# Expert result stores moved from the Pool DMA queue to the Activation queue in the MoE tile loop

A Trainium2 kernel in raw Bass, reviewed for correctness before it was run.

## The reference

~~~python
import jax, jax.numpy as jnp
from jax import lax
import numpy as np
D_MODEL = 1024
BATCH = 1
SEQ = 256
DEPTH = 2
GRID_W = 64
CTX_LEN = 256
FOURIER_GROUPS = 4
FOURIER_GROUP_DIM = 128
FOURIER_DIM = FOURIER_GROUPS * FOURIER_GROUP_DIM
MLA_HEADS = 8
MLA_NOPE = 64
MLA_ROPE = 32
MLA_QK = MLA_NOPE + MLA_ROPE
MLA_V = 64
MLA_Q_LORA = 384
MLA_KV_LORA = 256
MLA_SCALE = MLA_QK ** -0.5
ROPE_PAIRS = MLA_ROPE // 4
ROPE_BASE = 10000.0
Q_BLOCK = 128
RWKV_HEADS = 8
RWKV_HEAD = 64
RWKV_DIM = RWKV_HEADS * RWKV_HEAD
DECAY_LORA = 64
AAA_LORA = 64
GATE_LORA = 128
RWKV_IN = 3 * RWKV_DIM + DECAY_LORA + AAA_LORA + GATE_LORA
GN_EPS = 64e-5
N_BRANCHES = 3
IN_SIZES = (FOURIER_DIM, MLA_Q_LORA, MLA_KV_LORA, MLA_ROPE, RWKV_IN, D_MODEL, D_MODEL, D_MODEL)
IN_DIM = FOURIER_DIM + MLA_Q_LORA + MLA_KV_LORA + MLA_ROPE + RWKV_IN + N_BRANCHES * D_MODEL
N_EXPERTS = 16
N_GROUPS = 4
EXPERTS_PER_GROUP = N_EXPERTS // N_GROUPS
GROUP_SCORE_TOPK = 2
TOP_K = 2
EXPERT_FF = 512
SHARED_FF = 512
NORM_EPS = 1e-6
kernel_name = "hybrid_fourier_mla_rwkv7_moe_dit"
F32 = jnp.float32
def rmsnorm(x, g):
    xf = x.astype(F32)
    return (xf * lax.rsqrt(jnp.mean(xf * xf, axis=-1, keepdims=True) + NORM_EPS)).astype(x.dtype) * g
def split_cols(p, sizes):
    return jnp.split(p, np.cumsum(sizes)[:-1].tolist(), axis=-1)
def axial_rope_tables(row, col):
    inv = ROPE_BASE ** (-jnp.arange(ROPE_PAIRS, dtype=F32) / ROPE_PAIRS)
    ang = jnp.stack([row, col], axis=-1).astype(F32)[..., None] * inv
    return jnp.cos(ang), jnp.sin(ang)
def rope_2d(x, cos, sin):
    xr = x.reshape(x.shape[:-1] + (2, 2, ROPE_PAIRS))
    x1, x2 = xr[..., 0, :], xr[..., 1, :]
    c, s = cos[None, :, None], sin[None, :, None]
    out = jnp.stack([x1 * c - x2 * s, x2 * c + x1 * s], axis=-2)
    return out.reshape(x.shape).astype(x.dtype)
def fourier_mix(p):
    B, T, _ = p.shape
    z = p.astype(F32).reshape(B, T, FOURIER_GROUPS, FOURIER_GROUP_DIM)
    f = jnp.fft.fft2(z, axes=(1, 3), norm="ortho").real
    return f.reshape(B, T, FOURIER_DIM).astype(p.dtype)
def mla_project(c_q, c_kv, k_r, q_norm_g, kv_norm_g, w_uq, w_ukv, cos=None, sin=None):
    B, T, _ = c_q.shape
    q = (rmsnorm(c_q, q_norm_g) @ w_uq).reshape(B, T, MLA_HEADS, MLA_QK)
    kv = (rmsnorm(c_kv, kv_norm_g) @ w_ukv).reshape(B, T, MLA_HEADS, MLA_NOPE + MLA_V)
    q_nope, q_rope = q[..., :MLA_NOPE], q[..., MLA_NOPE:]
    k_nope, v = kv[..., :MLA_NOPE], kv[..., MLA_NOPE:]
    k_rope = k_r[:, :, None, :]
    if cos is not None:
        q_rope = rope_2d(q_rope, cos, sin)
        k_rope = rope_2d(k_rope, cos, sin)
    q = jnp.concatenate([q_nope, q_rope], axis=-1)
    k = jnp.concatenate([k_nope, jnp.broadcast_to(k_rope, (B, T, MLA_HEADS, MLA_ROPE))], axis=-1)
    return q, k, v
def attend(q, k, v):
    s = jnp.einsum('bqhd,bkhd->bhqk', q, k).astype(F32) * MLA_SCALE
    p = jax.nn.softmax(s, axis=-1).astype(v.dtype)
    return jnp.einsum('bhqk,bkhd->bqhd', p, v)
def latent_attention(q, k_lat, v_lat, k_ctx, v_ctx):
    B, T, H, _ = q.shape
    k = jnp.concatenate([k_lat, k_ctx], axis=1)
    v = jnp.concatenate([v_lat, v_ctx], axis=1)
    qb = q.reshape(B, T // Q_BLOCK, Q_BLOCK, H, MLA_QK).transpose(1, 0, 2, 3, 4)
    o = lax.map(lambda qi: attend(qi, k, v), qb)
    return o.transpose(1, 0, 2, 3, 4).reshape(B, T, H * MLA_V)
def centred_shift(p):
    pad = jnp.pad(p, ((0, 0), (1, 1), (0, 0)))
    return 0.5 * (pad[:, :-2] + pad[:, 2:])
def wkv_scan(r, w, k, v, a, b, S0, reverse):
    xs = tuple(jnp.moveaxis(t, 1, 0) for t in (r, w, k, v, a, b))
    def step(S, inp):
        rt, wt, kt, vt, at, bt = inp
        sa = jnp.einsum('bhvk,bhk->bhv', S, at)
        S = S * wt[:, :, None, :] + sa[..., None] * bt[:, :, None, :] + vt[..., None] * kt[:, :, None, :]
        return S, jnp.einsum('bhvk,bhk->bhv', S, rt)
    S_fin, ys = lax.scan(step, S0, xs, reverse=reverse)
    return S_fin, jnp.moveaxis(ys, 0, 1)
def rwkv_mix(p, S0, mu, w0, w_up, a0, a_up, g_up, k_k, k_a, r_k, gn_g, gn_b):
    B, T, _ = p.shape
    H, N = RWKV_HEADS, RWKV_HEAD
    xs = (p + (centred_shift(p) - p) * mu).astype(F32)
    r, k, v, xw, xa, xg = split_cols(xs, (RWKV_DIM, RWKV_DIM, RWKV_DIM, DECAY_LORA, AAA_LORA, GATE_LORA))
    g = jax.nn.sigmoid(xg) @ g_up
    rh, vh = r.reshape(B, T, H, N), v.reshape(B, T, H, N)
    kk = (k * k_k).reshape(B, T, H, N)
    kk = kk * lax.rsqrt(jnp.sum(kk * kk, axis=-1, keepdims=True) + 1e-12)
    ys, bonuses, finals = [], [], []
    for d in range(2):
        w = -jax.nn.softplus(-(w0[d] + jnp.tanh(xw) @ w_up[d])) - 0.5
        decay = jnp.exp(-jnp.exp(w)).reshape(B, T, H, N)
        a = jax.nn.sigmoid(a0[d] + xa @ a_up[d]).reshape(B, T, H, N)
        kd = k.reshape(B, T, H, N) * (1.0 + (a - 1.0) * k_a.reshape(H, N))
        s_fin, yd = wkv_scan(rh, decay, kd, vh, -kk, kk * a, S0[d], reverse=(d == 1))
        ys.append(yd)
        bonuses.append(jnp.sum(rh * kd * r_k, axis=-1, keepdims=True) * vh)
        finals.append(s_fin)
    y = ys[0] + ys[1]
    mean = jnp.mean(y, axis=-1, keepdims=True)
    var = jnp.mean(jnp.square(y - mean), axis=-1, keepdims=True)
    y = ((y - mean) * lax.rsqrt(var + GN_EPS)).reshape(B, T, RWKV_DIM) * gn_g + gn_b
    y = (y + (bonuses[0] + bonuses[1]).reshape(B, T, RWKV_DIM)) * g
    return y.astype(p.dtype), jnp.stack(finals)
def merge_branches(fa, attn, rw, ga, gb, gc, w_a, w_b, w_c, w_out):
    merged = (jax.nn.sigmoid(ga) * (fa @ w_a) + jax.nn.sigmoid(gb) * (attn @ w_b)
              + jax.nn.sigmoid(gc) * (rw @ w_c))
    return merged @ w_out
def moe(h, router_w, router_b, w_gate, w_up, w_down, sw_gate, sw_up, sw_down):
    T = h.shape[0]
    scores = jax.nn.sigmoid((h @ router_w).astype(F32))
    sel = (scores + router_b.astype(F32)).reshape(T, N_GROUPS, EXPERTS_PER_GROUP)
    group_score = lax.top_k(sel, GROUP_SCORE_TOPK)[0].sum(-1)
    best = jnp.argmax(group_score, axis=-1)
    in_group = jax.nn.one_hot(best, N_GROUPS, dtype=F32)[..., None] > 0
    masked = jnp.where(in_group, sel, -jnp.inf).reshape(T, N_EXPERTS)
    _, idx = lax.top_k(masked, TOP_K)
    wts = jnp.take_along_axis(scores, idx, axis=-1)
    wts = wts / jnp.sum(wts, axis=-1, keepdims=True)
    combine = jnp.einsum('tk,tke->te', wts, jax.nn.one_hot(idx, N_EXPERTS, dtype=F32)).astype(h.dtype)
    y = (jax.nn.silu(h @ sw_gate) * (h @ sw_up)) @ sw_down
    for gi in range(N_GROUPS):
        e = slice(gi * EXPERTS_PER_GROUP, (gi + 1) * EXPERTS_PER_GROUP)
        hg = jnp.einsum('td,edf->tef', h, w_gate[e])
        hu = jnp.einsum('td,edf->tef', h, w_up[e])
        y = y + jnp.einsum('tef,efd->td', jax.nn.silu(hg) * hu * combine[:, e, None], w_down[e])
    return y
def setup_inputs(seed: int = 0) -> dict:
    key = jax.random.key(seed)
    ks = iter(jax.random.split(key, 40))
    def nrm(shape, scale):
        return jax.random.normal(next(ks), shape, F32) * scale
    def gain(shape):
        return 1.0 + nrm(shape, 0.01)
    D, L = D_MODEL, DEPTH
    return {
        "x": nrm((BATCH, SEQ, D), 1.0),
        "c": nrm((BATCH, D), 1.0),
        "ctx": nrm((BATCH, CTX_LEN, D), 1.0),
        "c_ctx": nrm((D,), 1.0),
        "w_ada": nrm((L, D, 6 * D), 0.5 * D ** -0.5),
        "b_ada": nrm((L, 6 * D), 0.01),
        "norm1_g": gain((L, D)),
        "norm2_g": gain((L, D)),
        "w_in": nrm((L, D, IN_DIM), D ** -0.5),
        "q_norm_g": gain((L, MLA_Q_LORA)),
        "kv_norm_g": gain((L, MLA_KV_LORA)),
        "w_uq": nrm((L, MLA_Q_LORA, MLA_HEADS * MLA_QK), MLA_Q_LORA ** -0.5),
        "w_ukv": nrm((L, MLA_KV_LORA, MLA_HEADS * (MLA_NOPE + MLA_V)), MLA_KV_LORA ** -0.5),
        "rwkv_mu": jax.random.uniform(next(ks), (L, RWKV_IN), F32),
        "rwkv_w0": nrm((L, 2, RWKV_DIM), 1.0),
        "rwkv_w_up": nrm((L, 2, DECAY_LORA, RWKV_DIM), 0.1 * DECAY_LORA ** -0.5),
        "rwkv_a0": nrm((L, 2, RWKV_DIM), 0.5),
        "rwkv_a_up": nrm((L, 2, AAA_LORA, RWKV_DIM), AAA_LORA ** -0.5),
        "rwkv_g_up": nrm((L, GATE_LORA, RWKV_DIM), GATE_LORA ** -0.5),
        "rwkv_k_k": 0.85 + nrm((L, RWKV_DIM), 0.05),
        "rwkv_k_a": 1.0 + nrm((L, RWKV_DIM), 0.05),
        "rwkv_r_k": nrm((L, RWKV_HEADS, RWKV_HEAD), 0.1),
        "rwkv_gn_g": gain((L, RWKV_DIM)),
        "rwkv_gn_b": nrm((L, RWKV_DIM), 0.01),
        "w_proj_a": nrm((L, FOURIER_DIM, D), FOURIER_DIM ** -0.5),
        "w_proj_b": nrm((L, MLA_HEADS * MLA_V, D), (MLA_HEADS * MLA_V) ** -0.5),
        "w_proj_c": nrm((L, RWKV_DIM, D), RWKV_DIM ** -0.5),
        "w_out": nrm((L, D, D), D ** -0.5),
        "router_w": nrm((D, N_EXPERTS), D ** -0.5),
        "router_b": nrm((N_EXPERTS,), 0.01),
        "exp_w_gate": nrm((L, N_EXPERTS, D, EXPERT_FF), D ** -0.5),
        "exp_w_up": nrm((L, N_EXPERTS, D, EXPERT_FF), D ** -0.5),
        "exp_w_down": nrm((L, N_EXPERTS, EXPERT_FF, D), EXPERT_FF ** -0.5),
        "sh_w_gate": nrm((L, D, SHARED_FF), D ** -0.5),
        "sh_w_up": nrm((L, D, SHARED_FF), D ** -0.5),
        "sh_w_down": nrm((L, SHARED_FF, D), SHARED_FF ** -0.5),
        "final_norm_g": gain((D,)),
    }
def reference(x, c, ctx, c_ctx, w_ada, b_ada, norm1_g, norm2_g, w_in, q_norm_g, kv_norm_g, w_uq, w_ukv,
              rwkv_mu, rwkv_w0, rwkv_w_up, rwkv_a0, rwkv_a_up, rwkv_g_up, rwkv_k_k, rwkv_k_a, rwkv_r_k,
              rwkv_gn_g, rwkv_gn_b, w_proj_a, w_proj_b, w_proj_c, w_out, router_w, router_b,
              exp_w_gate, exp_w_up, exp_w_down, sh_w_gate, sh_w_up, sh_w_down, final_norm_g):
    B, T, D = x.shape
    rows = T // GRID_W
    row = jnp.repeat(jnp.arange(rows), GRID_W)
    col = jnp.tile(jnp.arange(GRID_W), rows)
    cos, sin = axial_rope_tables(row, col)
    zero_state = jnp.zeros((2, B, RWKV_HEADS, RWKV_HEAD, RWKV_HEAD), F32)
    for l in range(DEPTH):
        last = l == DEPTH - 1
        mod_lat = (jax.nn.silu(c) @ w_ada[l] + b_ada[l])[:, None, :]
        mod_ctx = (jax.nn.silu(c_ctx) @ w_ada[l] + b_ada[l])[None, None, :]
        sh1, sc1, g1, sh2, sc2, g2 = jnp.split(mod_lat, 6, axis=-1)
        csh1, csc1, cg1, csh2, csc2, cg2 = jnp.split(mod_ctx, 6, axis=-1)
        h_lat = rmsnorm(x, norm1_g[l]) * (1.0 + sc1) + sh1
        h_ctx = rmsnorm(ctx, norm1_g[l]) * (1.0 + csc1) + csh1
        pf_l, pq_l, pkv_l, pkr_l, pr_l, ga_l, gb_l, gc_l = split_cols(h_lat @ w_in[l], IN_SIZES)
        pf_c, pq_c, pkv_c, pkr_c, pr_c, ga_c, gb_c, gc_c = split_cols(h_ctx @ w_in[l], IN_SIZES)
        q_l, k_l, v_l = mla_project(pq_l, pkv_l, pkr_l, q_norm_g[l], kv_norm_g[l], w_uq[l], w_ukv[l], cos, sin)
        q_c, k_c, v_c = mla_project(pq_c, pkv_c, pkr_c, q_norm_g[l], kv_norm_g[l], w_uq[l], w_ukv[l])
        attn_lat = latent_attention(q_l, k_l, v_l, k_c, v_c)
        rw = (rwkv_mu[l], rwkv_w0[l], rwkv_w_up[l], rwkv_a0[l], rwkv_a_up[l], rwkv_g_up[l],
              rwkv_k_k[l], rwkv_k_a[l], rwkv_r_k[l], rwkv_gn_g[l], rwkv_gn_b[l])
        y_ctx, s_ctx = rwkv_mix(pr_c, zero_state, *rw)
        y_lat, _ = rwkv_mix(pr_l, s_ctx, *rw)
        out_lat = merge_branches(fourier_mix(pf_l), attn_lat, y_lat, ga_l, gb_l, gc_l,
                                 w_proj_a[l], w_proj_b[l], w_proj_c[l], w_out[l])
        x = x + g1 * out_lat
        moe_w = (router_w, router_b, exp_w_gate[l], exp_w_up[l], exp_w_down[l],
                 sh_w_gate[l], sh_w_up[l], sh_w_down[l])
        m_lat = rmsnorm(x, norm2_g[l]) * (1.0 + sc2) + sh2
        x = x + g2 * moe(m_lat.reshape(B * T, D), *moe_w).reshape(B, T, D)
        if not last:
            attn_ctx = attend(q_c, k_c, v_c).reshape(B, CTX_LEN, MLA_HEADS * MLA_V)
            out_ctx = merge_branches(fourier_mix(pf_c), attn_ctx, y_ctx, ga_c, gb_c, gc_c,
                                     w_proj_a[l], w_proj_b[l], w_proj_c[l], w_out[l])
            ctx = ctx + cg1 * out_ctx
            m_ctx = rmsnorm(ctx, norm2_g[l]) * (1.0 + csc2) + csh2
            ctx = ctx + cg2 * moe(m_ctx.reshape(B * CTX_LEN, D), *moe_w).reshape(B, CTX_LEN, D)
    return rmsnorm(x, final_norm_g)
_drawn_inputs = setup_inputs
def setup_inputs(seed=0):
    import zlib
    import numpy as np
    out = dict(_drawn_inputs(seed))
    spreads = {}
    factors = {'norm1_g': 4.141,
     'q_norm_g': 8.0,
     'kv_norm_g': 8.0,
     'rwkv_w_up': 8.0,
     'rwkv_k_k': 4.017,
     'rwkv_gn_g': 33.91,
     'rwkv_gn_b': 25.24,
     'final_norm_g': 29.107,
     'norm2_g': 3.555}
    for name, (base, spread) in spreads.items():
        noise = np.random.default_rng([zlib.crc32(name.encode()), seed]).standard_normal(out[name].shape)
        drawn = base * np.exp(spread * noise) if base else spread * noise
        out[name] = __import__('jax').numpy.asarray(drawn.astype(out[name].dtype))
    for name, factor in factors.items():
        out[name] = (out[name] * factor).astype(out[name].dtype)
    return out
~~~

## The kernel before

This version passed the check below.

Parts that the change does not touch are left out, as marked.

~~~python
from contextlib import ExitStack
import math
import numpy as np
import concourse.bass as bass
from concourse import mybir
F32 = mybir.dt.float32
ALU = mybir.AluOpType
ACT = mybir.ActivationFunctionType
AX_X = mybir.AxisListType.X
P = 128
D = 1024
KD = D // P
DEPTH = 2
SEQ, CTX = 256, 256
T = SEQ + CTX
GRID_W = 64
FG, FGD = 4, 128
HEADS, NOPE, ROPE, VD = 8, 64, 32, 64
QK = NOPE + ROPE
QL, KVL = 384, 256
SCALE = QK ** -0.5
RH, RN = 8, 64
RD = RH * RN
RJ = RD // P
RIN = 3 * RD + 64 + 64 + 128
RT = RIN // P
NE, NG, EPG, FF = 16, 4, 4, 512
FK = FF // P
EPS = 1e-6
GN_EPS = 64e-5
DECAY = math.exp(-0.5)
CH = 64
NCH = SEQ // CH
GROUP = 32
TILE_ROWS = [3 * GROUP, 2 * GROUP]
TILES = [(T * 2 // TILE_ROWS[0] + NE + 1) // 2 * 2, SEQ * 2 // TILE_ROWS[1] + NE]
NTAB = max(TILES)
ZEROS = 256
LEVELS = [2, 4, 8, 16, 32]
C_F, C_Q = 0, 512
C_KV = C_Q + QL
C_R = C_KV + KVL + ROPE
C_G = C_R + RIN
IN_DIM = C_G + 3 * D
VEC = {}
# ... lines 46 to 50 left out
NVEC = _n
CON = {}
# ... lines 53 to 59 left out
NCON = _n
NDFT = 2 * FGD + 4 * SEQ
HW = 3 * QK + 2 * NOPE
NSLOT = 3
N_ADA = 12
L_F, L_Q, L_KV, L_DFT, L_UKV, L_R, L_K, L_V, L_WAG, L_LORA = range(N_ADA, N_ADA + 10)
L_MERGE = L_LORA + 1
L_OUT = L_MERGE + 12
L_EXP = L_OUT + 2
PER_LAYER = L_EXP + 3
assert N_ADA % NSLOT == 0 and L_EXP % NSLOT == 0 and PER_LAYER % NSLOT == 0
ROUNDS = PER_LAYER // NSLOT
def build(nc, xT, cT, vec, fng, rb, rw, w_ada, w_in, headw, w_ukv, lora, w_a, w_b, w_c, w_out,
          eg, eu, ed, sg, su, sd, con, dft, out):
    xg = nc.dram_tensor("expert_rows", [(NTAB + 1) * P, D], F32).ap()
    width = [T, SEQ]
    with ExitStack() as ctx:
        def sb(name, shape):
            return ctx.enter_context(nc.sbuf_tensor(name, shape, F32))
        sems = {}
        def sem(name):
            if name not in sems:
                sems[name] = ctx.enter_context(nc.semaphore(name))
            return sems[name]
        ps = ctx.enter_context(nc.psum_tensor("ps", [P, 8, 512], F32))
        X = sb("X", [P, KD, T])
        H = sb("H", [P, KD, T])
# ... lines 87 to 99 left out
        WORK = 28928
        SETS = NSLOT * 4096
        memory = sb("memory", [P, SETS + WORK])
        W = memory[:, 0:SETS].rearrange("p (s n) -> p s n", s=NSLOT)
        work = memory[:, SETS:]
        zeros = work[:, WORK - ZEROS:]
        pos = ctx.enter_context(nc.sbuf_tensor("pos", [P, 2 * T // P], mybir.dt.int32))
        tile_expert = ctx.enter_context(nc.sbuf_tensor("tile_expert", [P, NTAB], mybir.dt.int32))
        tile_pairs = ctx.enter_context(nc.sbuf_tensor("tile_pairs", [P, DEPTH], mybir.dt.int32))
# ... lines 109 to 115 left out
        FO, AO, Y = place(0, 4), place(2048, 4), place(4096, 4)
        GX, WA = place(6144, 1), place(6656, 1)
        TOP = 7168
        ROW = place(TOP, 3)
        CP = place(TOP + 1536, KD, 32)
        RS = place(TOP, 2)
        FZ, FA = place(TOP, 4), place(TOP + 2048, 2)
        CQ, CKV = place(TOP + 3072, 3), place(TOP + 4608, 2)
        KR, VT = place(TOP + 5632, 1), place(TOP + 6144, 4)
        SQ, RQ = place(TOP + 8192, 5), place(TOP + 10752, 2)
        RP = place(TOP + 11776, 2)
        Qh, Kh, Pb, PT = (place(TOP + 12800 + 1024 * n, 2) for n in range(4))
        Vh, WH = place(TOP + 16896, 2, 256), place(TOP + 17408, 2, HW)
        R, V, KK = (place(TOP + 2048 * n, 4) for n in range(3))
        B = [place(TOP + 2048 * (3 + d), 4) for d in range(2)]
        K1 = place(TOP + 2048 * 5, 4)
        KDs = [place(TOP + 2048 * 6, 4), K1]
        LW = [place(TOP + 2048 * (7 + d), 4) for d in range(2)]
        SCR = TOP + 2048 * 9
        PP = work[:, SCR:SCR + 2 * 2 * 258].rearrange("p (b s n) -> p b s n", b=2, s=2)
        TS = place(SCR + 1032, 2)
        DA = place(SCR, 2)
# ... lines 138 to 150 left out
        XX = [[quads(inv[d][:, 256 * p:256 * p + 512], 2) for d in range(2)] for p in range(2)]
        MV = [[raw[d][:, 256 * p:256 * p + 512] for d in range(2)] for p in range(2)]
        ER = [[quads(piece(2), 2) for d in range(2)] for p in range(2)]
        BK = [[piece(2) for d in range(2)] for p in range(2)]
        TWICE = {"XT": [[quads(inv[d][:, 512 * p:512 * p + 256]) for d in range(2)] for p in range(2)],
# ... lines 156 to 162 left out
        ONCE = {"X": [quads(inv[d][:, 256:512]) for d in range(2)], "M": [quads(raw[d][:, 256:512]) for d in range(2)],
# ... lines 164 to 168 left out
        BTS = [ONCE[name] for name in ("bE2", "bKk", "bE2", "bKk", "MT")]
        M, SG = place(TOP, 8), place(TOP + 4096, 2)
        TM = place(TOP + 5120, 1)
        W2 = work[:, 0:SETS].rearrange("p (s n) -> p s n", s=NSLOT)
        sets = [W, W2]
        MT_ = place(SETS, 4, D)
        YT = MT_
        HS = place(SETS + 4096, 4)
        XG, YG = place(SETS + 6144, 2, D), place(SETS + 8192, 2, D)
        XGT = place(SETS + 10240, KD, P)
        SIL, HID, HIDT = (place(SETS + 11264 + 512 * n, 1) for n in range(3))
        RO = SETS + 12800
        rt = [work[:, RO + 128 * n:RO + 128 * n + 128] for n in range(10)]
        small16 = [work[:, RO + 1280 + 16 * n:RO + 1296 + 16 * n] for n in range(8)]
        TAB = work[:, RO + 1408:RO + 1408 + NTAB * NE]
# ... lines 184 to 190 left out
        PH = {"act": 0, "dve": 0, "pool": 0, "pe": 0}
# ... lines 192 to 227 left out
        STEPS = 2 * NCH
# ... lines 229 to 247 left out
        def _(sp):
# ... lines 249 to 260 left out
            for l in range(DEPTH):
                def ada(g):
                    return rows(w_ada[l, :, bass.ds(g * 512, 512)], KD), KD, 512
                for s in range(NSLOT):
                    its = pairs_before + 1
# ... lines 266 to 281 left out
                with sp.Fori(1, HEADS // 2) as i:
                    for b in range(2):
                        sp.wait_ge(sem(f"heads_made{b}"), l * (HEADS // 2) + i)
                        sp.dma_start(WH[:, b, :], headw[l, bass.ds(2 * i + b, 1), :, :].rearrange("h p n -> p (h n)"))\
                            .then_inc(sem(f"headw_loaded{b}"), 16)
                load(l, L_K, rows(w_in[l, :, C_R + 512:C_R + 1024], KD), KD, 512, "fourier_ready", sum(four[:l + 1]))
# ... lines 288 to 290 left out
                def gate(b, g):
                    return rows(w_in[l, :, bass.ds(C_G + b * D + g * 512, 512)], KD), KD, 512
                def proj(b, g):
                    return rows((w_a, w_b, w_c)[b][l, :, bass.ds(g * 512, 512)], 4), 4, 512
                if l == 0:
                    sp.wait_ge(sem("constants_set"), 4)
                    for at in range(0, D, ZEROS):
                        sp.dma_start(xg[:, at:at + ZEROS].rearrange("(n p) c -> p n c", p=P),
                                     zeros.unsqueeze(1).broadcast_to([P, NTAB + 1, ZEROS])).then_inc(sem("rows_zeroed"), 16)
                load(l, L_MERGE, *gate(0, 0), "scan_over", l + 1)
# ... lines 301 to 317 left out
                sp.wait_ge(sem("rows_placed"), 16 * sum(2 * n for n in nqt[:l + 1]))
                tr = TILE_ROWS[l]
                def token_rows(j, b):
                    sp.dma_start(XG[0:tr, b, :], xg[bass.ds(j * tr, tr), :]).then_inc(sem(f"rows_loaded{b}"), 16)
                token_rows(0, 0)
                sp.wait_ge(sem("up_ready"), FK * (l + 1))
                pairs = pair_count(sp, l)
                with sp.Fori(0, pairs) as i:
                    it = pairs_before + i
                    for b in range(2):
                        e = sp.value_load(tile_expert[0:1, bass.ds(2 * i + b, 1)], min_val=0, max_val=NE - 1)
                        sp.wait_ge(sem(f"tile_up{b}"), it + 1)
                        for n, src in ((0, eg), (1, eu)):
                            sp.dma_start(sets[b][:, n, :].rearrange("p (k n) -> p k n", k=KD),
                                         rows(src[l, bass.ds(e, 1), :, :].rearrange("e d f -> (e d) f"), KD))\
                                .then_inc(sem(f"tile_loaded{n}{b}"), 16)
                        sp.wait_ge(sem(f"rows_turned{1 - b}"), it + 1 + b + (l if b else 0))
                        token_rows(2 * i + b + 1, 1 - b)
                        if b == 0:
                            sp.wait_ge(sem("down_ready"), KD * (l + 1))
                        sp.wait_ge(sem(f"tile_down{b}"), it + 1)
                        sp.dma_start(sets[b][:, 2, :].rearrange("p (k n) -> p k n", k=FK),
                                     rows(ed[l, bass.ds(e, 1), :, :].rearrange("e f d -> (e f) d"), FK))\
                            .then_inc(sem(f"tile_loaded2{b}"), 16)
                pairs_before = pairs_before + pairs
# ... lines 343 to 346 left out
        def _(pe):
# ... lines 348 to 365 left out
            for l in range(DEPTH):
# ... lines 367 to 675 left out
                pe.wait_ge(sem("down_added"), KD * (l + 1))
                tr = TILE_ROWS[l]
                groups = tr // GROUP
                def turn_rows(b):
                    for k in range(KD):
                        ins = pe.transpose(ps[:, k // 4, (k % 4) * P:(k % 4) * P + tr], XG[0:tr, b, k * P:k * P + P],
                                           ident[0:tr, 0:tr])
                    return ins.then_inc(sem(f"rows_turned{b}"), 1)
                pe.wait_ge(sem("route_ready"), l + 1)
# ... lines 685 to 687 left out
                with pe.Fori(0, pairs) as i:
                    it = pairs_before + i
                    for b in range(2):
                        jt = 2 * it + b
                        pe.wait_ge(sem("rows_copied"), 2 * jt + 2 * l + 2)
                        pe.wait_ge(sem(f"tile_loaded0{b}"), 16 * (it + 1))
                        pe.wait_ge(sem(f"tile_loaded1{b}"), 16 * (it + 1))
                        for g in range(groups):
                            for k in range(KD):
                                for c in range(4):
                                    cc = slice(GROUP * c, GROUP * c + GROUP)
                                    out_ = ps[cc, 2 + g // 2, (g % 2) * 256:(g % 2) * 256 + 256]
                                    ins = mm(out_.rearrange("p (x n) -> p x n", x=2),
                                             XGT[:, k, g * GROUP:g * GROUP + GROUP],
                                             sets[b][:, 0:2, k * 512 + c * P:k * 512 + c * P + P],
                                             start=(k == 0), stop=(k == KD - 1))
                        ins.then_inc(sem(f"tile_up{b}"), 1)
                        wait_apart(pe, f"rows_loaded{1 - b}", 16 * (it + 1 + b + (l if b else 0)))
                        turn_rows(1 - b)
                        pe.wait_ge(sem("tile_hidden"), jt + 1)
                        for g in range(groups):
                            ins = pe.transpose(ps[:, 4, g * P:g * P + P], HID[:, 0, g * P:g * P + P], ident)
                        ins.then_inc(sem("hidden_turned"), 1)
                        pe.wait_ge(sem("hidden_copied"), jt + 1)
                        pe.wait_ge(sem(f"tile_loaded2{b}"), 16 * (it + 1))
                        pe.wait_ge(sem("result_copied"), 2 * jt + 2)
                        for g in range(groups):
                            last = g == groups - 1
                            at = 0 if last else g * 256
                            for k in range(FK):
                                for c in range(4):
                                    cc = slice(GROUP * c, GROUP * c + GROUP)
                                    ins = mm(ps[cc, 6 if last else 5, at:at + 256],
                                             HIDT[:, 0, g * P + k * GROUP:g * P + k * GROUP + GROUP],
                                             sets[b][:, 2, k * D + c * 256:k * D + c * 256 + 256],
                                             start=(k == 0), stop=(k == FK - 1))
# ... lines 724 to 735 left out
        def _(act):
# ... lines 737 to 761 left out
            for l in range(DEPTH):
# ... lines 763 to 865 left out
                def correct(k):
                    N = l * STEPS + k
# ... lines 868 to 875 left out
                    decays(0, d)
                    decays_before(0, d)
                    growths(0, d)
                for k in range(STEPS):
                    N = l * STEPS + k
                    more = k + 1 < STEPS
                    turns(k)
                    if k:
                        correct(k - 1)
                    for n in range(len(LEVELS)):
                        for d in range(2):
                            act.wait_ge(sem("joined"), level(N, n, d))
                            act.copy(flat(ONCE["P"][d]), part(d, 3, 0)).then_inc(sem("joined_copied"), 1)
                        if more and n == 0:
                            log_decays(k + 1)
                        if more and n == 2:
                            decays(k + 1, 0)
                        if more and n == 3:
                            decays_before(k + 1, 0)
                            growths(k + 1, 0)
                            decays(k + 1, 1)
                            decays_before(k + 1, 1)
                            growths(k + 1, 1)
                correct(STEPS - 1)
                handover("act", act, act.copy(dummy[:, 1:2], epst[:, 0:1]))
                for j in range(RJ):
                    act.wait_ge(sem("head_vars"), RJ * l + j + 1)
                    rsqrt(B[0][:, j, :], ps[:, 4 * (j % 2) + 3, :], RN, 2).then_inc(sem("head_rstd"), 1)
                handover("act", act, act.copy(dummy[:, 1:2], epst[:, 0:1]))
                act.preload_act_table_set("sigmoid_and_others")
                for o in range(24 * l, 24 * l + 24):
                    act.wait_ge(sem("merge_gate"), o + 1)
                    if o - 24 * l >= 2:
                        act.wait_ge(sem("merged"), o - 1)
                    act.activation(SG[:, o % 2, 0:w], ps[:, 2 * (o % 4), 0:w], ACT.Sigmoid).then_inc(sem("merge_sigmoid"), 1)
                act.preload_act_table_set("natural_log_exp_and_others")
                handover("act", act, act.copy(dummy[:, 1:2], epst[:, 0:1]))
                handover("act", act, act.copy(dummy[:, 1:2], epst[:, 0:1]))
                norm(w, l, 1)
                nt = w // P
                act.wait_ge(sem("router_ready"), l + 1)
                act.activation(rt[0][:, 0:nt * NE], ps[:, 7, 0:nt * NE], ACT.Sigmoid).then_inc(sem("router_scores"), 1)
                for t in range(nt):
                    at = sum(nqt[:l]) + t
                    act.wait_ge(sem("tokens_turned"), at + 1)
                    for half in range(2):
                        act.copy(MT_[:, t, 512 * half:512 * half + 512], ps[:, 2 * (t % 2) + half, :])\
                           .then_inc(sem("tokens_copied"), 1)
                act.preload_act_table_set("silu_and_others")
                for j in range(FK):
                    act.wait_ge(sem("gate_ready"), FK * l + j + 1)
                    act.activation(HS[:, j, 0:w], ps[:, 2 * (j % 2), 0:w], ACT.Silu).then_inc(sem("gate_silu"), 1)
                tr = TILE_ROWS[l]
                groups = tr // GROUP
                gates = ps[:, 2:4, :].rearrange("p b (g x n) -> p (b g) x n", g=2, x=2)[:, 0:groups, 0, :]
                three = lambda x: x[:, 0, 0:groups * P].rearrange("p (g n) -> p g n", n=P)
                def copy_rows(b, count):
                    act.wait_ge(sem(f"rows_turned{b}"), count)
                    act.copy(XGT[:, 0:4, 0:tr], ps[:, 0, :].rearrange("p (k n) -> p k n", n=P)[:, :, 0:tr])\
                       .then_inc(sem("rows_copied"), 1)
                act.wait_ge(sem("route_ready"), l + 1)
                pairs = pair_count(act, l)
                copy_rows(0, pairs_before + l + 2)
                with act.Fori(0, pairs) as i:
                    it = pairs_before + i
                    for b in range(2):
                        jt = 2 * it + b
                        act.wait_ge(sem(f"tile_up{b}"), it + 2)
                        act.activation(three(SIL), gates, ACT.Silu).then_inc(sem("tile_silu"), 1)
                        copy_rows(1 - b, it + 2 + b + (l if b else 0))
                        act.wait_ge(sem("hidden_turned"), jt + 1)
                        act.copy(HIDT[:, 0, 0:groups * P], ps[:, 4, 0:groups * P]).then_inc(sem("hidden_copied"), 1)
                        act.wait_ge(sem("tile_half"), jt + 1)
                        act.wait_ge(sem("result_free"), jt + 1)
                        act.copy(YG[:, b, 0:(groups - 1) * 256], ps[:, 5, 0:(groups - 1) * 256]).then_inc(sem("result_copied"), 1)
                act.preload_act_table_set("natural_log_exp_and_others")
                handover("act", act, act.copy(dummy[:, 1:2], epst[:, 0:1]))
                pairs_before = pairs_before + pairs
            norm(SEQ)
        @block.vector
        def _(dve):
            link = Chain(dve, "dve_order")
            tt, stt, ts = dve.tensor_tensor, dve.scalar_tensor_tensor, dve.tensor_scalar
            def over():
                handover("dve", dve, dve.memset(dummy[:, 0:1], 0.0))
            norms = 0
            def odd_squares(w):
                for k in range(1, KD, 2):
                    tt(H[:, k, 0:w], X[:, k, 0:w], X[:, k, 0:w], ALU.mult).then_inc(sem("squares1"), 1)
            def norm(w, l, n):
                nonlocal norms
                norms += 1
                odd_squares(w)
                dve.wait_ge(sem("rstd"), norms)
                for k in range(KD):
                    tt(H[:, k, 0:w], X[:, k, 0:w], RS[:, 0, 0:w], ALU.mult).then_inc(sem("normed"), 1)
                over()
            dve.wait_ge(sem("params"), 16 * 7)
            pairs_before = 0
            for l in range(DEPTH):
                w = width[l]
                def vec_(name, j=0, n=1):
                    return vecs[:, l, VEC[name] + j:VEC[name] + j + n]
                link(dve.memset(CP, 0.0))
                dve.wait_ge(sem("csil"), 1)
                dve.tensor_copy(CP[:, :, 0:2], csil[:]).then_inc(sem("csil"), 1)
                with dve.Fori(0, N_ADA // NSLOT) as i:
                    at = N_ADA * l + i * NSLOT
                    def row(s):
                        dve.wait_ge(sem("ada_rows"), at + s + 1)
                        dve.tensor_copy(ROW[:, s, :], ps[:, s, :]).then_inc(sem("ada_copied"), 1)
                    def cols(s):
                        dve.wait_ge(sem("ada_cols"), at + s + 1)
                        c = (i * NSLOT + s) * 4
                        tt(mod[:, bass.ds(c, 4), :], ps[:, 3 + s, 0:8].rearrange("p (c q) -> p c q", q=2),
                           vecs[:, l, bass.ds(VEC["bada"] + c, 4)].unsqueeze(2).broadcast_to([P, 4, 2]), ALU.add)\
                            .then_inc(sem("ada_mod"), 1)
                    row(0)
                    row(1)
                    cols(0)
                    row(2)
                    cols(1)
                    cols(2)
                dve.wait_ge(sem("ada_mod"), N_ADA * (l + 1) + 1)
                for n, name in enumerate(("n1", "n2")):
                    for s in range(2):
                        stt(gsc[:, n, :, s], mod[:, 24 * n + 8:24 * n + 16, s], 1.0, vec_(name, 0, KD), ALU.add, ALU.mult)
                over()
                norm(T, l, 0)
                over()
                base = sum(four[:l])
                for u in range(four[l]):
                    dve.wait_ge(sem("fourier_first"), base + u + 1)
                    if u >= 2:
                        dve.wait_ge(sem("fourier_ready"), base + u - 1)
                    dve.tensor_copy(FA[:, u % 2, :], ps[:, u % 2, :]).then_inc(sem("fourier_mid"), 1)
                over()
                rr = slice(NOPE, QK)
                cos, sin = (cons[rr, CON[x]:CON[x] + SEQ] for x in ("cos", "sin"))
                dve.wait_ge(sem("key_turned"), l + 1)
                link(tt(RP[rr, 0, 0:SEQ], ps[rr, 2, 0:SEQ], sin, ALU.mult))
                link(tt(KR[rr, 0, 0:SEQ], KR[rr, 0, 0:SEQ], cos, ALU.mult))
                link(tt(KR[rr, 0, 0:SEQ], KR[rr, 0, 0:SEQ], RP[rr, 0, 0:SEQ], ALU.add))
                for b in range(2):
                    dve.tensor_copy(Kh[rr, b, :], KR[rr, 0, :])
                dve.wait_ge(sem("lora_rstd"), 2 * l + 1)
                for k in range(3):
                    stt(CQ[:, k, 0:w], CQ[:, k, 0:w], vec_("qg", k), RQ[:, 0, 0:w], ALU.mult, ALU.mult)
                dve.wait_ge(sem("lora_rstd"), 2 * l + 2)
                for k in range(2):
                    ins = stt(CKV[:, k, :], CKV[:, k, :], vec_("kvg", k), RQ[:, 1, :], ALU.mult, ALU.mult)
# ... lines 1027 to 1029 left out
                def prepare(i, b):
                    h = l * HEADS + 2 * i + b
                    dve.tensor_copy(Vh[:, b, :].rearrange("p (c n) -> p c n", n=VD),
                                    VT[:, :, bass.ds((2 * i + b) * VD, VD)])
                    dve.wait_ge(sem("query_turned"), h + 1)
                    link(tt(RP[rr, 0, 0:SEQ], ps[rr, 2, 0:SEQ], sin, ALU.mult))
                    link(tt(Qh[rr, b, 0:SEQ], Qh[rr, b, 0:SEQ], cos, ALU.mult))
                    tt(Qh[rr, b, 0:SEQ], Qh[rr, b, 0:SEQ], RP[rr, 0, 0:SEQ], ALU.add).then_inc(sem("query_done"), 1)
                def attend(i, b, ahead):
# ... lines 1039 to 1058 left out
                    half = slice(b * VD, b * VD + VD)
                    dve.tensor_copy(work[half, bass.ds(2048 + i * T, w)], ps[half, 7, 0:w])\
                       .then_inc(sem("heads_out"), 1)
                prepare(0, 0)
# ... lines 1063 to 1292 left out
                link(ts(tiles, count, 0.0, None, ALU.is_gt))
                tr = TILE_ROWS[l]
                groups = tr // GROUP
                for q in range(1, -(-w // tr)):
                    link(stt(tiles, count, float(q * tr), tiles, ALU.is_gt, ALU.add))
                link(dve.tensor_tensor_scan(upto, ones[:, 0:NE], tiles, 0.0, ALU.mult, ALU.add))
                link(tt(base, upto, tiles, ALU.subtract))
                link(ts(base, base, float(tr), None, ALU.mult))
                link(tt(v3(rt[3], nt, NE), ps[:, 7, 0:n16].rearrange("p (n q) -> p n q", q=NE),
                        base.unsqueeze(1).broadcast_to([P, nt, NE]), ALU.add))
# ... lines 1303 to 1324 left out
                def copy_rows(b, count):
                    dve.wait_ge(sem(f"rows_turned{b}"), count)
                    dve.tensor_copy(XGT[:, 4:8, 0:tr], ps[:, 1, :].rearrange("p (k n) -> p k n", n=P)[:, :, 0:tr])\
                       .then_inc(sem("rows_copied"), 1)
                ups = ps[:, 2:4, :].rearrange("p b (g x n) -> p (b g) x n", g=2, x=2)[:, 0:groups, 1, :]
# ... lines 1330 to 1332 left out
                with dve.Fori(0, pairs) as i:
                    it = pairs_before + i
                    for b in range(2):
                        jt = 2 * it + b
                        dve.wait_ge(sem("tile_silu"), jt + 1)
                        tt(three(HID), three(SIL), ups, ALU.mult).then_inc(sem("tile_hidden"), 1)
                        copy_rows(1 - b, it + 2 + b + (l if b else 0))
                        dve.wait_ge(sem(f"tile_down{b}"), it + 2)
                        dve.wait_ge(sem("result_free"), jt + 1)
                        dve.tensor_copy(YG[:, b, (groups - 1) * 256:groups * 256], ps[:, 6, 0:256]).then_inc(sem("result_copied"), 1)
                for t in range(nt):
                    at = sum(nqt[:l]) + t
# ... lines 1345 to 1362 left out
        def _(pool):
# ... lines 1364 to 1368 left out
            for n, (name, count) in enumerate((
                    ("ada_mod", 1), ("heads_out", 1), ("tile_up0", 1), ("tile_up1", 1),
                    ("rows_turned0", 1), ("rows_turned1", 1), ("tile_down0", 1), ("tile_down1", 1), ("result_copied", 2),
                    ("result_free", 2))):
                pool.memset(starts[:, n:n + 1], 0.0).then_inc(sem(name), count)
            pool.wait_ge(sem("params"), 16 * 7)
            pairs_before = 0
            for l in range(DEPTH):
                for stage in ("ada", "norm1", "ina", "fourier", "lora", "attn"):
                    over()
                for col in (0, SEQ + 1):
                    ins = pool.memset(PP[:, :, :, col:col + 1], 0.0)
                ins.then_inc(sem("rin_padded"), 1)
                over()
                pool.memset(Y[:, :, :], 0.0)
                for d in range(2):
                    pool.memset(ONCE["S"][d], 0.0).then_inc(sem("state"), 1)
                over()
                def blocks(k, n, d):
                    N = l * STEPS + k
                    if n == 0:
                        pool.wait_ge(sem("coupling"), nth(N, d))
                    elif n == 1:
                        pool.wait_ge(sem("grams"), nth(N, d, 3, 2))
                    else:
                        pool.wait_ge(sem("joined"), level(N, n - 2, d))
                        pool.wait_ge(sem("inverse"), inverses(N, 0, d))
                    if n == len(LEVELS) - 1:
                        pool.wait_ge(sem("blocks"), level(N, n - 1, d))
                    tt(BTS[n][d], ONCE["MT"][d], over_pairs(con_(f"lev{LEVELS[n]}")), ALU.mult).then_inc(sem("blocks"), 1)
                def decays_before(k, d):
                    N = l * STEPS + k
                    pool.wait_ge(sem("cumulated"), nth(N, d))
                    x = TWICE["E3"][k % 2][d]
                    tt(x, ONCE["L"][d], x, ALU.subtract).then_inc(sem("before"), 1)
                def queries(k, d):
                    N = l * STEPS + k
                    pool.wait_ge(sem("totals"), nth(N, d))
                    pool.wait_ge(sem("exps"), nth(N, d, 3))
                    x = TWICE["Rq"][k % 2][d]
                    tt(x, R[:, :, columns(k, d)], x, ALU.mult).then_inc(sem("queries"), 1)
                for d in range(2):
                    decays_before(0, d)
                for d in range(2):
                    queries(0, d)
                for k in range(STEPS):
                    more = k + 1 < STEPS
                    for n in range(len(LEVELS)):
                        for d in range(2):
                            blocks(k, n, d)
                        if more and n == 3:
                            decays_before(k + 1, 0)
                    if more:
                        decays_before(k + 1, 1)
                        for d in range(2):
                            queries(k + 1, d)
                over()
                pool.memset(dummy[:, 3:4], 0.0).then_inc(sem("scan_over"), 1)
                over()
                pool.memset(dummy[:, 3:4], 0.0).then_inc(sem("post_over"), 1)
                for stage in ("merge", "out", "norm2"):
                    over()
                nt = nqt[l]
                tr = TILE_ROWS[l]
                pool.wait_ge(sem("rows_zeroed"), 16 * D // ZEROS)
                pool.wait_ge(sem("tokens_copied"), 2 * sum(nqt[:l + 1]))
                for c in range(2):
                    pool.wait_ge(sem("placed"), 2 * l + c + 1)
                    for t in range(nt):
                        pool.indirect_dma_start(xg, bass.IndirectOffsetOnAxis(pos[:, c * nt + t:c * nt + t + 1], 0),
                                                MT_[:, t, :], None).then_inc(sem("rows_placed"), 16)
                pool.wait_ge(sem("route_ready"), l + 1)
                pairs = pair_count(pool, l)
                with pool.Fori(0, pairs) as i:
                    it = pairs_before + i
                    for b in range(2):
                        pool.wait_ge(sem("result_copied"), 4 * it + 2 * b + 4)
                        for c in range(4):
                            pool.dma_start(xg[bass.ds((2 * i + b) * tr, tr), c * 256:c * 256 + 256]
                                           .rearrange("(g t) n -> t g n", t=GROUP),
                                           YG[GROUP * c:GROUP * c + GROUP, b, 0:tr * 8].rearrange("p (g n) -> p g n", n=256))\
                                .then_inc(sem("result_stored"), 16)
                        pool.wait_ge(sem("result_free"), 2 * it + b + 2)
                        wait_apart(pool, "result_stored", 128 * it + 64 * (b + 1))
                        pool.memset(starts[:, 15:16], 0.0).then_inc(sem("result_free"), 1)
                pool.wait_ge(sem("rows_placed"), 16 * sum(2 * n for n in nqt[:l + 1]))
                for t in range(nt):
                    at = sum(nqt[:l]) + t
                    if t >= 2:
                        pool.wait_ge(sem("choices_turned"), at - 1)
                    for c in range(2):
                        pool.indirect_dma_start(YT[:, 2 * (t % 2) + c, :], None, xg,
                                                bass.IndirectOffsetOnAxis(pos[:, c * nt + t:c * nt + t + 1], 0))\
                            .then_inc(sem(f"choices_loaded{t % 2}"), 16)
                over()
                pairs_before = pairs_before + pairs
            over()
def constants():
    con = np.zeros((P, NCON), np.float64)
    def put(name, a):
        con[0:a.shape[0], CON[name]:CON[name] + a.shape[1]] = a
    part = np.arange(P)
    put("ident", np.eye(P))
    put("ones", np.ones((P, P)))
    put("groups", part[:, None] % 32 == np.arange(2)[None])
    put("heads", (part[:, None] // RN == part[None] // RN) * 1.0)
    rot = np.zeros((QK, QK))
    half = ROPE // 4
    for axis in range(2):
        for n in range(half):
            first = NOPE + axis * 2 * half + n
            rot[first + half, first] = -1.0
            rot[first, first + half] = 1.0
    put("rot", rot)
    a, b = np.arange(P)[:, None] % CH, np.arange(CH)[None]
    put("minus0", -1.0 * (a < b))
    put("minus1", -1.0 * (a > b))
    put("incl0", a <= b)
    put("incl1", a >= b)
    put("strict0", a < b)
    put("strict1", a > b)
    def level(n):
        return (a // (2 * n) == b // (2 * n)) & (a // n != b // n)
    put("pair0", -1.0 * ((a > b) & level(1)))
    put("pair1", -1.0 * ((a < b) & level(1)))
    put("eye", a == b)
    put("lev1", level(1))
    for n in LEVELS:
        put(f"lev{n}", level(n))
    put("reset", np.tile((np.arange(RJ * CH) % CH != 0) * 1.0, (P, 1)))
    put("before", part[:, None] < part[None])
    put("iota", np.tile(np.arange(NTAB), (P, 1)))
    put("prio", np.tile(np.arange(NE, 0, -1.0), (P, 1)))
    t = np.arange(SEQ)
    inv = (10000.0 ** (-np.arange(half, dtype=np.float32) / np.float32(half))).astype(np.float32)
    ang = np.stack([t // GRID_W, t % GRID_W], -1).astype(np.float32)[..., None] * inv
    ang = np.repeat(ang[:, :, None, :], 2, 2).reshape(SEQ, ROPE).T.astype(np.float64)
    con[NOPE:QK, CON["cos"]:CON["cos"] + SEQ] = np.cos(ang)
    con[NOPE:QK, CON["sin"]:CON["sin"] + SEQ] = np.sin(ang)
    ch = 2 * np.pi * np.outer(np.arange(FGD), np.arange(FGD)) / FGD
    tk = 2 * np.pi * np.outer(t, t) / SEQ
    ct, st = (f(tk) * SEQ ** -0.5 for f in (np.cos, np.sin))
    dft = np.concatenate([f(ch) * FGD ** -0.5 for f in (np.cos, np.sin)] +
                         [x[n * P:n * P + P] for x in (ct, -st) for n in range(2)], 1)
    return con.astype(np.float32), dft.astype(np.float32)
def kernel(**inputs):
    from concourse import bacc
    from concourse.bass_utils import run_bass_kernel_spmd
    a = {k: np.asarray(v) for k, v in inputs.items()}
    L = DEPTH
    def cols(x):
        x = x.reshape(*x.shape[:-1], -1, P)
        return np.moveaxis(x, -1, 0)
    tok = np.concatenate([a["x"][0], a["ctx"][0]], 0)
    xT = cols(tok).transpose(0, 2, 1).reshape(P, KD * T)
    cT = cols(np.stack([a["c"][0], a["c_ctx"]])).transpose(0, 2, 1).reshape(P, KD * 2)
    parts = [a["norm1_g"], a["norm2_g"], a["b_ada"], a["q_norm_g"], a["kv_norm_g"], a["rwkv_mu"],
# ... lines 1526 to 1532 left out
    arrays = dict(
        xT=xT, cT=cT, vec=vec, fng=cols(a["final_norm_g"]), rb=np.tile(a["router_b"][None], (P, 1)),
# ... lines 1535 to 1541 left out
    args = {k[3:]: nc.dram_tensor(k, v.shape, mybir.dt.from_np(v.dtype), kind="ExternalInput").ap()
            for k, v in arrays.items()}
    out = nc.dram_tensor("out", (P, KD, SEQ), F32, kind="ExternalOutput").ap()
# ... lines 1545 to 1549 left out
~~~

## The change

In the expert tile loop, the four stores that write a finished result tile from YG back to xg are now issued by the Activation engine, right after its own share of the PSUM evacuation. This takes the stores off the software descriptor path on Pool and puts them on the hardware path. Pool keeps the completion side: it waits on `result_stored` and hands the YG buffer back through `result_free`. With two YG buffers, the store of one tile can overlap the work on the next.

~~~diff
--- before.py
+++ after.py
@@ -947,8 +947,14 @@
                         act.copy(HIDT[:, 0, 0:groups * P], ps[:, 4, 0:groups * P]).then_inc(sem("hidden_copied"), 1)
                         act.wait_ge(sem("tile_half"), jt + 1)
                         act.wait_ge(sem("result_free"), jt + 1)
                         act.copy(YG[:, b, 0:(groups - 1) * 256], ps[:, 5, 0:(groups - 1) * 256]).then_inc(sem("result_copied"), 1)
+                        act.wait_ge(sem("result_copied"), 2 * jt + 4)
+                        for c in range(4):
+                            act.dma_start(xg[bass.ds((2 * i + b) * tr, tr), c * 256:c * 256 + 256]
+                                          .rearrange("(g t) n -> t g n", t=GROUP),
+                                          YG[GROUP * c:GROUP * c + GROUP, b, 0:tr * 8].rearrange("p (g n) -> p g n", n=256))\
+                                .then_inc(sem("result_stored"), 16)
                 act.preload_act_table_set("natural_log_exp_and_others")
                 handover("act", act, act.copy(dummy[:, 1:2], epst[:, 0:1]))
                 pairs_before = pairs_before + pairs
             norm(SEQ)
@@ -1441,14 +1447,8 @@
                 pairs = pair_count(pool, l)
                 with pool.Fori(0, pairs) as i:
                     it = pairs_before + i
                     for b in range(2):
-                        pool.wait_ge(sem("result_copied"), 4 * it + 2 * b + 4)
-                        for c in range(4):
-                            pool.dma_start(xg[bass.ds((2 * i + b) * tr, tr), c * 256:c * 256 + 256]
-                                           .rearrange("(g t) n -> t g n", t=GROUP),
-                                           YG[GROUP * c:GROUP * c + GROUP, b, 0:tr * 8].rearrange("p (g n) -> p g n", n=256))\
-                                .then_inc(sem("result_stored"), 16)
                         pool.wait_ge(sem("result_free"), 2 * it + b + 2)
                         wait_apart(pool, "result_stored", 128 * it + 64 * (b + 1))
                         pool.memset(starts[:, 15:16], 0.0).then_inc(sem("result_free"), 1)
                 pool.wait_ge(sem("rows_placed"), 16 * sum(2 * n for n in nqt[:l + 1]))
~~~

## The check

The check is the build for the chip, then a run in the instruction-level simulator with its race detector on. The run must end, and the outputs must be finite and agree with the reference within bounds. The ways it can end:

A. it passes
B. a data race: two accesses to the same memory (SBUF, PSUM or DRAM) that nothing orders, a PSUM bank conflict among them
C. a semaphore race: a wait that different increments can meet, or an increment or clear that is not ordered with a wait and can change what the wait sees
D. deadlock or hang: instructions wait on each other for ever, whether the build finds the cycle, the simulator stops, or the run times out
E. NaN or inf turns up in an output or on the way
F. wrong values: finite, but they differ from the reference by more than the check allows
G. a read of memory that was never written or still holds another tile's data, or an access out of bounds
H. the build refuses the kernel: no space, an operand or instruction that the hardware rules do not allow, or a check of the builder such as low-precision accumulation
I. the chip stops the program with an error

## The review, before the run

**YG contents before the store.** ACT writes columns `0:(groups - 1) * 256` and DVE writes the last 256. Both increment `result_copied`, which Pool seeds with 2. After tile jt the count is 2 + 2(jt + 1) = 2jt + 4, exactly the new `act.wait_ge(sem("result_copied"), 2 * jt + 4)`. DVE cannot supply a count for tile jt+1 early, because PE's down product for jt+1 first waits for `result_copied` 2(jt+1)+2 = 2jt+4. This wait is exact and also covers ACT's own copy.

**Deadlock.** ACT now waits for DVE's copy of the same tile. That copy needs `tile_silu`, `rows_turned`, `tile_down` and `result_free`, all supplied without anything ACT does later. Pool's `result_free` wait of jt+2 is the seed 2 plus its own jt earlier increments. No cycle was found.

**Access patterns and build rules.** The source and destination slices are copied unchanged, and `i`, `b` and `tr` exist in the ACT block. It is a plain fp32 copy with no cast or accumulation, so a hardware-generated DMA may do it. Its partition dimension is 32, and descriptor counts are small. SP already uses a run-time row offset into xg.

**xg ordering.** Tile j's rows are loaded and transposed long before its result exists. The prefetch touches tile j+1, which has other rows. Pool's last loop wait covers all stores before the final gathers and before the next layer's scatter. Safe.

**`result_stored`, the place that deserves the least trust.** Each tile adds 4 × 16 = 64. Pool waits for `128 * it + 64 * (b + 1)`, which is 64(jt + 1), then increments `result_free`.

In the old code Pool issued tile jt's four stores and reached this wait before it could issue those of jt+1. Only one group was outstanding, so 64(jt + 1) meant exactly tile jt.

Now ACT issues the stores and does not wait for `result_stored`. What holds ACT back at tile jt+1 is `result_free` ≥ jt+2. With the seed of 2, that needs only tiles 0 to jt−1 to be released.

Take jt = 0 and 1:
- Tile 0 needs `result_free` ≥ 1 and tile 1 needs ≥ 2; the seed meets both.
- ACT may therefore have eight stores outstanding, worth 128 counts on one semaphore.
- Pool's wait for 64 can be met by any mixture of the two groups.
- The other gates on tile 1, `tile_down`, `result_copied` and `tile_hidden`, do not depend on Pool having passed its wait for 64.
- The same holds for each later adjacent pair within a layer.

Queue order does not repair this. The Trainium skill's page on DMA bandwidth and descriptors says completion is not FIFO per issuing engine, and that two DMAs in flight sharing a semaphore let a later one's early counts fill an earlier one's wait. The file otherwise avoids this: `rows_loaded{b}`, `tile_loaded0{b}` and `choices_loaded{t % 2}` are split by buffer, while `result_stored` is one name for both halves of YG.

If the wait is met by the wrong counts, Pool frees YG[:, 0] while tile 0's store still reads it. ACT and DVE may then overwrite it for tile 2. Weight loads of several MiB per tile probably hide this in time, so values may come out right. A detector working from ordering should still object, and the semaphore fault arises at tile 1, before the possible YG overwrite at tile 2. A model that treats one queue's completions as ordered would let it pass.

**Numerics and uninitialised reads.** The arithmetic and written regions are unchanged.

A 12%, B 7%, C 75%, D 2%, E 0%, F 1%, G 1%, H 2%, I 0%.

Forecast: C

## The result

The version failed with a semaphore race.

~~~text
SemaphoreRace: Pool (I-17558) waits for semaphore $232 result_stored >= 64, which can be met by Activation (I-12637) (incremented it to 16), Activation (I-12642) (incremented it to 32), Activation (I-12647) (incremented it to 48), Activation (I-12652) (incremented it to 64) and also by Activation (I-12677) (incremented it to 80), Activation (I-12682) (incremented it to 96), Activation (I-12687) (incremented it to 112), Activation (I-12692) (incremented it to 128): on hardware the wait may pass after either.
~~~

## The repair

A later version passed the same check. Against the failing version:

~~~diff
--- before.py
+++ after.py
@@ -947,19 +947,19 @@
                         act.copy(HIDT[:, 0, 0:groups * P], ps[:, 4, 0:groups * P]).then_inc(sem("hidden_copied"), 1)
                         act.wait_ge(sem("tile_half"), jt + 1)
                         act.wait_ge(sem("result_free"), jt + 1)
                         act.copy(YG[:, b, 0:(groups - 1) * 256], ps[:, 5, 0:(groups - 1) * 256]).then_inc(sem("result_copied"), 1)
                         act.wait_ge(sem("result_copied"), 2 * jt + 4)
                         for c in range(4):
                             act.dma_start(xg[bass.ds((2 * i + b) * tr, tr), c * 256:c * 256 + 256]
                                           .rearrange("(g t) n -> t g n", t=GROUP),
                                           YG[GROUP * c:GROUP * c + GROUP, b, 0:tr * 8].rearrange("p (g n) -> p g n", n=256))\
-                                .then_inc(sem("result_stored"), 16)
+                                .then_inc(sem(f"result_stored{b}"), 16)
                 act.preload_act_table_set("natural_log_exp_and_others")
                 handover("act", act, act.copy(dummy[:, 1:2], epst[:, 0:1]))
                 pairs_before = pairs_before + pairs
             norm(SEQ)
         @block.vector
         def _(dve):
             link = Chain(dve, "dve_order")
             tt, stt, ts = dve.tensor_tensor, dve.scalar_tensor_tensor, dve.tensor_scalar
             def over():
@@ -1443,19 +1443,19 @@
                     for t in range(nt):
                         pool.indirect_dma_start(xg, bass.IndirectOffsetOnAxis(pos[:, c * nt + t:c * nt + t + 1], 0),
                                                 MT_[:, t, :], None).then_inc(sem("rows_placed"), 16)
                 pool.wait_ge(sem("route_ready"), l + 1)
                 pairs = pair_count(pool, l)
                 with pool.Fori(0, pairs) as i:
                     it = pairs_before + i
                     for b in range(2):
                         pool.wait_ge(sem("result_free"), 2 * it + b + 2)
-                        wait_apart(pool, "result_stored", 128 * it + 64 * (b + 1))
+                        wait_apart(pool, f"result_stored{b}", 64 * (it + 1))
                         pool.memset(starts[:, 15:16], 0.0).then_inc(sem("result_free"), 1)
                 pool.wait_ge(sem("rows_placed"), 16 * sum(2 * n for n in nqt[:l + 1]))
                 for t in range(nt):
                     at = sum(nqt[:l]) + t
                     if t >= 2:
                         pool.wait_ge(sem("choices_turned"), at - 1)
                     for c in range(2):
                         pool.indirect_dma_start(YT[:, 2 * (t % 2) + c, :], None, xg,
                                                 bass.IndirectOffsetOnAxis(pos[:, c * nt + t:c * nt + t + 1], 0))\
~~~

## Which parts matter

Each of these was run through the same check:

- only the part of the repair at lines 956 to 956 (from `.then_inc(sem("result_stored"), 16)`) of the failing version: deadlocked ("DeadlockException: Deadlock detected! / simulate(): machine quiescent with 13 timeline(s) still parked — deadlock: /   core 0 I-12625: parked on SemWait { wait: SyncWait { sync_type: semaphore, id: 231, ant_name: Some("result_free"), wait_mode: sem_ge_reg, wait_value: None, wait_reg: Some("Activation_tmp_12619") }, receive_overhead_ns: 8 }")
- only the part of the repair at lines 1452 to 1452 (from `wait_apart(pool, "result_stored", 128 * it + 64 * (b + 1))`) of the failing version: deadlocked ("DeadlockException: Deadlock detected! / simulate(): machine quiescent with 13 timeline(s) still parked — deadlock: /   core 0 I-12625: parked on SemWait { wait: SyncWait { sync_type: semaphore, id: 231, ant_name: Some("result_free"), wait_mode: sem_ge_reg, wait_value: None, wait_reg: Some("Activation_tmp_12619") }, receive_overhead_ns: 8 }")

## Why

**The fault.** ACT now issues each tile's four stores with `.then_inc(sem("result_stored"), 16)`, while Pool still waits `wait_apart(pool, "result_stored", 128 * it + 64 * (b + 1))`. One semaphore serves both YG buffers, and nothing stops ACT from issuing the next tile's stores before Pool's wait has passed.

**The arithmetic.** With `jt = 2 * it + b`, each tile adds 4 × 16 = 64, and Pool's wait is 64(jt + 1). ACT reaches tile jt's stores after `act.wait_ge(sem("result_free"), jt + 1)`. Pool's list of starting increments gives `("result_free", 2)`, so tile 0 needs 1 and tile 1 needs 2. Both are met before Pool has released any buffer.

ACT's new wait, `result_copied` at `2 * jt + 4`, concerns the contents of YG. DVE's copy, which it waits for, asks for the same `result_free` count of jt + 1, so for tiles 0 and 1 it needs no release by Pool.

So both tiles' stores can be outstanding while Pool stands at its first wait, for 64. Tile 0's four stores count to 16, 32, 48 and 64. Tile 1's count to 80, 96, 112 and 128. These are the two lists in the message, and the awaited value 64 is the wait at `it = 0`, `b = 0`. A mixture of the two groups can make up 64 before all of tile 0's stores have landed.

In the version before the change Pool both issued and waited. It could not issue tile 1's stores until it had passed the wait for tile 0, so one group was outstanding and the single name was enough. The move to another engine removed that order.

**What repairs it.** Two lines form one repair:
- The stores now increment `f"result_stored{b}"`.
- Pool waits on `f"result_stored{b}"` for `64 * (it + 1)`, because each buffer gets 64 per trip of the pair loop.

This is a cure. The next group on `result_stored0` after tile 0 is tile 2's, and ACT must first see `result_free` ≥ 3. The seed gives 2, and Pool adds the third only after its wait on `result_stored0` has passed. The same holds for `result_stored1`, with tiles 1 and 3 and `result_free` ≥ 4. On each name, only one group can be outstanding at a wait.

**The part runs.** Either line alone deadlocks, because one side then uses the split names and the other the old one.

In ACT's order, the `result_free` wait stands before the copy into YG and the stores. In Pool's order, the `result_free` wait comes first, then the wait on the stores, then the increment of `result_free`. Pool passes its first wait on the seed of 2 and then stops at the store wait, on a name that nothing increments. Its increment is never reached. ACT gets through tiles 0 and 1, and at tile 2 needs 3 where the count stays at 2. ACT waits for Pool, and Pool waits for a name that nobody raises. The tool names an ACT wait on `result_free`; it prints no value, and the tile number here comes from the count above.

**What has nothing to do with it.** ACT's `result_copied` wait and the stores' access patterns are the same in the version that passes.

**Not settled.** The body of `wait_apart` is left out above. No run shows whether YG would have been overwritten early, or values changed. Keeping one name and making ACT wait for the previous tile's release should also restore the order, at the cost of overlap; this was not run.

## On a chip

It can do harm on a chip: Pool may release `YG[:, 0]` while a store of tile 0 still reads it, and tile 2's copies could then put wrong rows into xg. The Trainium skill's page on DMA bandwidth and descriptors states that completion is not FIFO per issuing engine, and that two DMAs in flight on one semaphore let the later one's early counts satisfy the earlier one's wait. How often the timing of this kernel would allow it is not shown; tile 2's weight loads may usually hide it.

## The review in hindsight

The review was right in both cause and letter. The step that decided it was to set ACT's actual gate against Pool's wait: "With the seed of 2, that needs only tiles 0 to jt−1 to be released", followed by the count of eight outstanding stores worth 128 on one name. The tool's message carries the same numbers, a wait for 64 and increments running on to 128.

Two further steps kept it from stopping short. It asked what had made the single name safe before, and found that Pool could not issue tile jt+1's stores until it had passed the wait for tile jt. It then refused to let queue order stand in for that, and compared the name with `rows_loaded{b}` and its neighbours, which are split by buffer. It also separated the semaphore fault, possible from tile 1, from the YG overwrite, possible from tile 2, which fits its putting C above B. No real flaw shows in the steps that led to the forecast.

## What to carry to other kernels

When DMA issue moves to another engine while the completion wait stays behind, recount how many transfers on that semaphore can be outstanding; the old program order may have been the only limit. Count with the seeds: a buffer-free semaphore that starts at 2 can let two groups be in flight, so check whether a wait on the completion semaphore can be met by counts of the later group; here it could, and splitting the name by buffer cured it. Change the increments and the waits together, names and values both: either half alone deadlocked here.
